# A change to a kernel

A Trainium2 kernel in Tile. Each change is traced through the code before it is run; then its result is given, and at the end why.

## The inputs

From the reference program:

~~~python
D_MODEL = 1024
BATCH = 1
SEQ = 1024
DEPTH = 1
DEC_BATCH = 8
DEC_SEQ = 16
PAST_LEN = 256
CHUNK = 64
D_CONV = 512
CONV_W = 3
RWKV_HEADS = 8
HEAD_DIM = 64
D_RWKV = RWKV_HEADS * HEAD_DIM
LORA_DECAY = 64
LORA_AAA = 64
LORA_GATE = 128
GN_EPS = 64e-5
OFF_RKV = 3 * D_CONV
OFF_GATE = OFF_RKV + 3 * D_RWKV
D_IN = OFF_GATE + 2 * D_MODEL
PEER_HEADS = 8
PEER_KEYS = 128
N_EXPERTS = PEER_KEYS * PEER_KEYS
PEER_QDIM = 256
PEER_HALF = PEER_QDIM // 2
PEER_TOPK = 16
PEER_BLOCK = 128
RMS_EPS = 1e-6
kernel_name = "hybrid_conv_rwkv7_peer_stream_step"
_drawn_inputs = setup_inputs
def setup_inputs(seed: int = 0) -> dict:
    key = jax.random.key(seed)
    ks = jax.random.split(key, 40)
    f32 = jnp.float32
    def nrm(k, shape, scale):
        return jax.random.normal(k, shape, f32) * scale
    L = DEPTH
    return {
        "x_prompt": nrm(ks[0], (BATCH, SEQ, D_MODEL), 1.0),
        "x_sample": nrm(ks[1], (DEC_BATCH, DEC_SEQ, D_MODEL), 1.0),
        "state_conv": nrm(ks[2], (L, DEC_BATCH, CONV_W - 1, D_CONV), 1.0),
        "state_shift": nrm(ks[3], (L, DEC_BATCH, D_MODEL), 1.0),
        "state_wkv": nrm(ks[4], (L, DEC_BATCH, RWKV_HEADS, HEAD_DIM, HEAD_DIM), 0.1),
        "norm1_g": 1.0 + nrm(ks[5], (L, D_MODEL), 0.02),
        "w_in": nrm(ks[6], (L, D_MODEL, D_IN), D_MODEL ** -0.5),
        "conv_w": nrm(ks[7], (L, CONV_W, D_CONV), 0.5),
        "mu_rkv": jax.random.uniform(ks[8], (L, 3 * D_RWKV), f32),
        "mu_wag": jax.random.uniform(ks[9], (L, 3, D_MODEL), f32),
        "w0": -1.0 + nrm(ks[10], (L, D_RWKV), 1.0),
        "w1": nrm(ks[11], (L, D_MODEL, LORA_DECAY), D_MODEL ** -0.5),
        "w2": nrm(ks[12], (L, LORA_DECAY, D_RWKV), 0.5 * LORA_DECAY ** -0.5),
        "a0": nrm(ks[13], (L, D_RWKV), 0.5),
        "a1": nrm(ks[14], (L, D_MODEL, LORA_AAA), D_MODEL ** -0.5),
        "a2": nrm(ks[15], (L, LORA_AAA, D_RWKV), 0.5 * LORA_AAA ** -0.5),
        "g1": nrm(ks[16], (L, D_MODEL, LORA_GATE), D_MODEL ** -0.5),
        "g2": nrm(ks[17], (L, LORA_GATE, D_RWKV), LORA_GATE ** -0.5),
        "k_k": 0.85 + nrm(ks[18], (L, D_RWKV), 0.05),
        "k_a": 1.0 + nrm(ks[19], (L, D_RWKV), 0.05),
        "r_k": nrm(ks[20], (L, RWKV_HEADS, HEAD_DIM), 0.1),
        "gn_w": 1.0 + nrm(ks[21], (L, D_RWKV), 0.02),
        "gn_b": nrm(ks[22], (L, D_RWKV), 0.02),
        "w_pa": nrm(ks[23], (L, D_CONV, D_MODEL), D_CONV ** -0.5),
        "w_pb": nrm(ks[24], (L, D_RWKV, D_MODEL), D_RWKV ** -0.5),
        "w_o": nrm(ks[25], (L, D_MODEL, D_MODEL), D_MODEL ** -0.5),
        "norm2_g": 1.0 + nrm(ks[26], (L, D_MODEL), 0.02),
        "peer_wq": nrm(ks[27], (L, D_MODEL, PEER_HEADS * PEER_QDIM), D_MODEL ** -0.5),
        "peer_keys": nrm(ks[28], (L, PEER_HEADS, 2, PEER_KEYS, PEER_HALF), PEER_HALF ** -0.5),
        "peer_u": nrm(ks[29], (L, N_EXPERTS, D_MODEL), D_MODEL ** -0.5),
        "peer_v": nrm(ks[30], (L, N_EXPERTS, D_MODEL), 0.5 * PEER_HEADS ** -0.5),
        "norm_f_g": 1.0 + nrm(ks[31], (D_MODEL,), 0.02),
    }
def setup_inputs(seed=0):
    import zlib
    import numpy as np
    out = dict(_drawn_inputs(seed))
    spreads = {}
    factors = {'k_k': 3.682, 'gn_w': 7.391, 'gn_b': 7.373, 'norm2_g': 4.754, 'norm_f_g': 2.898}
    for name, (base, spread) in spreads.items():
        noise = np.random.default_rng([zlib.crc32(name.encode()), seed]).standard_normal(out[name].shape)
        drawn = base * np.exp(spread * noise) if base else spread * noise
        out[name] = __import__('jax').numpy.asarray(drawn.astype(out[name].dtype))
    for name, factor in factors.items():
        out[name] = (out[name] * factor).astype(out[name].dtype)
    return out
~~~

## The kernel

This version passes the check below. Parts that the changes do not touch are left out, as marked.

~~~python
import itertools
import math
from contextlib import ExitStack
import concourse.bass as bass
import concourse.tile as tile
from concourse import mybir
from concourse._compat import with_exitstack
F32 = mybir.dt.float32
F32R = mybir.dt.float32r
BF = mybir.dt.bfloat16
I32 = mybir.dt.int32
U32 = mybir.dt.uint32
U16 = mybir.dt.uint16
AF = mybir.ActivationFunctionType
OP = mybir.AluOpType
AX = mybir.AxisListType
D = 1024
KB = D // 128
CDEC = math.exp(-0.5)
NEG = -3.0e38
PAIRS = [16 // (r + 1) for r in range(16)]
STARTS = [sum(PAIRS[:r]) for r in range(16)]
NCAND = sum(PAIRS)
GROUPS = [[0, 1, 2], [3, 4, 5], [6, 7, "S"]]
DENSE = [3, 4, 5, 6]
ND = len(DENSE) * 128
EG = 4
NPT = 8
NSL = 26
LAT = 350
AHEAD = 2
SPREAD = 20000
PACE_B, PACE_D = (1700, 1600, 2000), (2400, 2300, 2500)
NGT = 4
def _const_arrays():
    import numpy as np
    i = np.arange(128)
    s, t = i[:, None], i[None, :]
    p, t = s % 64, np.arange(64)[None]
    ms = [p < t, p <= t, (p < t) & (p // 16 == t // 16), (p <= t) & (p // 16 == t // 16)]
    for n in (16, 32):
        ms.append((p // (2 * n) == t // (2 * n)) & ((p // n) % 2 == 0) & ((t // n) % 2 == 1))
    ms.append(p // 16 == t // 16)
    t = i[None, :]
    reset_p = np.tile((np.arange(384) % 64 != 0)[None], (128, 1))
    reset_s = reset_p.copy()
    reset_s[:, 256:] = (np.arange(128) % 16 != 0)[None]
    rep = lambda v: np.tile(np.asarray(v)[None], (128, 1))
    seq = s % 64 // 16 == np.arange(4)[None]
    dst = np.diff(np.asarray(STARTS), prepend=0)
    j = np.arange(32)[None]
    parts = ms + [reset_p, reset_s, rep(STARTS), rep(dst), rep(np.arange(16)), seq, j == s % 32,
                  j // 16 == s % 32 // 16, j[:, :16] == s % 16, rep(i)]
    bf = np.concatenate([np.asarray(m).astype(np.float32) for m in parts], axis=1)
    f = np.eye(128, dtype=np.float32)
    return np.ascontiguousarray(bf), np.concatenate([f, (s // 64 == t // 64).astype(np.float32)], axis=1)
OFF_S = 2 * 64
OFF_LV, OFF_B16 = 4 * 64, 6 * 64
OFF_RST = 7 * 64
OFF_ST = OFF_RST + 768
OFF_SEQ = OFF_ST + 48
OFF_I32, OFF_H16, OFF_I16 = OFF_SEQ + 4, OFF_SEQ + 36, OFF_SEQ + 68
OFF_IOTA = OFF_I16 + 16
NBF = OFF_IOTA + 128
C_G1, C_G2 = 0, 8
C_CW = 16
C_MU = 28
C_W0, C_A0, C_KK, C_KA, C_GW, C_GB, C_RK = 40, 44, 48, 52, 56, 60, 64
C_MW = 68
NCOL = 92
@with_exitstack
def body(ctx, tc, A):
    nc = tc.nc
    S, G = nc.scalar, nc.gpsimd
    cst = ctx.enter_context(tc.tile_pool(name="cst", bufs=1))
    psv = ctx.enter_context(tc.tile_pool(name="psv", bufs=1, space=bass.MemoryType.PSUM))
    sp = ctx.enter_context(tc.tile_pool(name="sp", bufs=1))
    dram = ctx.enter_context(tc.tile_pool(name="dram", bufs=1, space=bass.MemoryType.DRAM))
    bctx = ExitStack()
    psum = bctx.enter_context(tc.tile_pool(name="psum", bufs=1, space=bass.MemoryType.PSUM))
    bp = bctx.enter_context(tc.tile_pool(name="bp", bufs=1))
    _c = [0]
    def T(pool, shape, dt=F32, tag=None, bufs=None):
        _c[0] += 1
        kw = {}
        if tag is not None:
            kw["tag"] = tag
        if bufs is not None:
            kw["bufs"] = bufs
        return pool.tile(shape, dt, name=f"{tag or 'c'}_{_c[0]}", **kw)
    class Tensor:
        def __init__(self):
            self.ns = 0.0
            self.last = None
            self.in_order = True
        def chain(self, ins):
            if self.in_order:
                behind(ins, self.last)
            self.last = ins
            return ins
        def matmul(self, out, lhsT, rhs, side=False, **kw):
            n = math.prod(rhs.shape[1:])
            if rhs.dtype == F32R:
                self.ns += max(n, 256) * 0.4225
            else:
                self.ns += max(n, 64) * 1.69 * max(lhsT.shape[1], 64) / 128
            ins = nc.tensor.matmul(out, lhsT, rhs, **kw)
            return ins if side else self.chain(ins)
        def transpose(self, *a, side=False):
            self.ns += 109
            ins = nc.tensor.transpose(*a)
            return ins if side else self.chain(ins)
    P = Tensor()
    class Vector:
        last = None
        def __getattr__(self, name):
            def issue(*a, **kw):
                self.last = getattr(nc.vector, name)(*a, **kw)
                return self.last
            return issue
    V = Vector()
    def behind(ins, anchor):
        if anchor is not None:
            tc.add_manual_dep(ins.ins, anchor.ins.name,
                              mybir.DependencyInfo(mybir.DependencyClass.NoSync, mybir.DependencyReason.DATA),
                              reason="order of emission")
    mains = [None, None]
    def mm_ps(shape=(128, 512)):
        return T(psum, list(shape), F32, "mm", 3)
    spare = [psum, "rk", 3]
    def rk_ps(shape=(128, 512)):
        return T(spare[0], list(shape), F32, spare[1], spare[2])
    def f32(ap):
        return ap.bitcast(F32)
    kbf = T(cst, [128, NBF], BF)
    G.dma_start(kbf, A["cbf"])
    kf = T(cst, [128, 256])
    nc.sync.dma_start(kf, A["cf"])
    ident, bones = kf[:, 0:128], kf[:, 128:256]
    cols = T(cst, [128, NCOL])
    nc.sync.dma_start(cols, A["cols"])
    w2a2 = T(bp, [128, 512])
    nc.scalar.dma_start(w2a2, A["w2a2"])
    g2t = T(bp, [128, 512])
    nc.scalar.dma_start(g2t, A["g2"])
    mhalf = T(cst, [128, 1])
    V.memset(mhalf, -0.5)
    half = T(cst, [128, 28])
    V.tensor_scalar(half[:, 0:12], cols[:, C_CW:C_CW + 12], 0.5, None, op0=OP.mult)
    V.tensor_scalar(half[:, 12:20], cols[:, C_W0:C_W0 + 8], 0.5, None, op0=OP.mult)
    V.tensor_scalar(half[:, 20:24], cols[:, C_KA:C_KA + 4], 0.5, None, op0=OP.mult)
    V.tensor_scalar(half[:, 24:28], cols[:, C_KA:C_KA + 4], -0.5, None, op0=OP.mult)
    brk = T(bp, [128, 4, 128])
    for hb in range(4):
        V.tensor_scalar(brk[:, hb], bones, cols[:, C_RK + hb:C_RK + hb + 1], None, op0=OP.mult)
    zlast = T(cst, [128, 12])
    V.memset(zlast, 0.0)
    llast = T(cst, [128, 2])
    V.memset(llast, 0.0)
    ulast = T(cst, [128, 4, 2])
    V.memset(ulast, 0.0)
    wkv = []
    for hb in range(4):
        wkv.append([T(bp, [128, 128]) for _ in range(2)])
        for t in wkv[hb]:
            G.memset(t, 0.0)
    cex = T(cst, [128, 32 * 32 + 32])
    G.memset(cex, 0.0)
    dt_d = T(dram, [len(DENSE), 128, 3, 128])
    c_d = T(dram, [len(DENSE), 4, 128, 128, 32])
    x2_d = T(dram, [9, 128, D])
    xn2_d = T(dram, [9, 128, D])
    xin = A["x"]
    yout = A["o_y"]
    def rstd_of(x):
        ss = T(sp, [128, 3], F32, "rstd", 4)
        for c in range(2):
            junk = T(spare[0], [128, 512], F32, spare[1], spare[2])
            S.activation(junk, x[:, c * 512:(c + 1) * 512], AF.Square, accum_out=ss[:, c:c + 1])
        V.tensor_tensor(ss[:, 0:1], ss[:, 0:1], ss[:, 1:2], op=OP.add)
        V.tensor_scalar(ss[:, 1:2], ss[:, 0:1], 1.0 / D, 1e-6, op0=OP.mult, op1=OP.add)
        G.tensor_tensor(ss[:, 2:3], ss[:, 1:2], mhalf, op=OP.pow)
        return ss[:, 2:3]
    def halves(raw):
        out = []
        for part in raw:
            h = T(bp, [128, 512], F32R, "wh", 3)
            S.activation(h, part, AF.Copy)
            lo = T(bp, [128, 512], F32R, "wl", 3)
            (G if out else V).tensor_tensor(lo, part, f32(h), op=OP.subtract)
            out.append((h, lo))
        return out
    def split_w(src):
        raw = []
        for c in range(2):
            r = T(bp, [128, 512], F32, "raw", 3)
            nc.sync.dma_start(r, src[:, c * 512:(c + 1) * 512])
            raw.append(r)
        return halves(raw)
    def split_x(x, tag, shape, bufs):
        h = T(bp, shape, F32R, tag, bufs)
        S.activation(h, x, AF.Copy)
        lo = T(bp, shape, F32R, tag, bufs)
        V.tensor_tensor(lo, x, f32(h), op=OP.subtract)
        return h, lo
    def proj_steps(ps, w, xs, n, kbs):
        xh, xl = xs
        kbs = list(kbs)
        for i, (kw, kx) in enumerate(kbs):
            wh, wl = w[kw // 4]
            o = kw % 4 * 128
            a, b = wh[:, o:o + 128], wl[:, o:o + 128]
            P.matmul(ps, a, xh(kx), start=i == 0, stop=False)
            P.matmul(ps, b, xh(kx), start=False, stop=False)
            P.matmul(ps, a, xl(kx), start=False, stop=i == len(kbs) - 1)
            yield
    def proj(*args):
        for _ in proj_steps(*args):
            pass
    def weave(mains, fill, flush=True):
        mains = list(mains)
        while mains:
            for m in list(mains):
                ns = next(m, "end")
                if ns == "end":
                    mains.remove(m)
                    continue
                yield
                end = P.ns + (LAT if ns is None else ns)
                while P.ns < end and next(fill, "end") != "end":
                    yield
        if flush:
            for _ in fill:
                yield
    def slot():
        return T(bp, [128, 392], F32, "sl", NSL)
    def base(g):
        tiles = GROUPS[g]
        smp = tiles[-1] == "S"
        npt = len([t for t in tiles if t != "S"]) * 128
        n = len(tiles) * 128
        ext = n + 8 if smp else n
        row0 = sum(len(q) for q in GROUPS[:g])
        last = g == len(GROUPS) - 1
        xh = T(bp, [128, KB, 392], F32R, "xT", 2)
        xl = T(bp, [128, KB, 392], F32R, "xT", 2)
        xs = []
        for j in range(len(tiles)):
            x = T(bp, [128, D], F32, "row", 3)
            nc.sync.dma_start(x, xin[(row0 + j) * 128:(row0 + j + 1) * 128])
            r = rstd_of(x)
            S.activation(x, x, AF.Copy, scale=r)
            xs.append(x)
        for kb in range(KB):
            ps = mm_ps()
            for j, x in enumerate(xs):
                P.transpose(ps[:, j * 128:(j + 1) * 128], x[:, kb * 128:(kb + 1) * 128], ident)
            S.activation(xh[:, kb, :n], ps[:, :n], AF.Copy, scale=cols[:, C_G1 + kb:C_G1 + kb + 1])
            V.scalar_tensor_tensor(xl[:, kb, :n], ps[:, :n], cols[:, C_G1 + kb:C_G1 + kb + 1],
                                   f32(xh[:, kb, :n]), op0=OP.mult, op1=OP.subtract)
        if smp:
            ss = T(bp, [128, KB, 8], F32, "shst", 1)
            nc.sync.dma_start(ss, A["state_shift"])
            S.activation(xh[:, :, n:n + 8], ss, AF.Copy)
            V.tensor_tensor(xl[:, :, n:n + 8], ss, f32(xh[:, :, n:n + 8]), op=OP.subtract)
        if last:
            sh = T(bp, [128, KB, 9], F32, "shout", 1)
            V.tensor_tensor(sh[:, :, 0:1], f32(xh[:, :, npt - 1:npt]), f32(xl[:, :, npt - 1:npt]), op=OP.add)
            V.tensor_tensor(sh[:, :, 1:9], f32(xh[:, :, npt + 15:n:16]), f32(xl[:, :, npt + 15:n:16]), op=OP.add)
            nc.sync.dma_start(A["o_shift"], sh)
        full = [(k, k) for k in range(KB)]
        nt = len(tiles)
        def to_tokens(ps, x):
            for j in range(nt):
                P.transpose(ps[:, j * 128:(j + 1) * 128], x[:, j * 128:(j + 1) * 128], ident)
        def X(m):
            return (lambda k: xh[:, k, :m]), (lambda k: xl[:, k, :m])
        def win(blk):
            return split_w(A["w_in"][blk])
        def shift_add(dst, cur, prev, lastcol, op):
            V.tensor_tensor(dst[:, 1:n], prev[:, 0:n - 1], cur[:, 1:n], op=op)
            V.tensor_tensor(dst[:, 0:1], lastcol, cur[:, 0:1], op=op)
            if smp:
                V.tensor_tensor(dst[:, npt:n:16], prev[:, n:n + 8], cur[:, npt:n:16], op=op)
            if not last:
                V.tensor_copy(lastcol, prev[:, npt - 1:npt])
        yield
        lor = []
        for b in range(2):
            raw = T(bp, [128, 1024], F32, "row", 3)
            nc.sync.dma_start(raw, A["lora1"][b])
            wb = T(bp, [128, 1024], F32, "row", 3)
            r3 = raw.rearrange("p (k c) -> p k c", k=KB)
            b3 = wb.rearrange("p (k c) -> p k c", k=KB)
            parts = ((0, 64, 0), (64, 128, 1)) if b == 0 else ((0, 128, 2),)
            for c0, c1, m in parts:
                mu = cols[:, C_MW + 8 * m:C_MW + 8 * m + 8]
                V.tensor_tensor(b3[:, :, c0:c1], r3[:, :, c0:c1],
                                mu[:, :, None].to_broadcast([128, KB, c1 - c0]), op=OP.mult)
            V.tensor_tensor(raw, raw, wb, op=OP.subtract)
            psb = mm_ps()
            proj(psb[:, :ext], halves((wb[:, 0:512], wb[:, 512:])), X(ext), ext, full)
            psa = mm_ps()
            proj(psa[:, :n], halves((raw[:, 0:512], raw[:, 512:])), X(n), n, full)
            yb = slot()
            S.activation(yb[:, :ext], psb[:, :ext], AF.Copy)
            t1 = slot()
            shift_add(t1, psa, yb, llast[:, b:b + 1], OP.add)
            if b == 0:
                S.activation(t1[0:64, :n], t1[0:64, :n], AF.Tanh)
            else:
                S.activation(t1[:, :n], t1[:, :n], AF.Tanh, scale=0.5)
                V.tensor_scalar(t1[:, :n], t1[:, :n], 0.5, 0.5, op0=OP.mult, op1=OP.add)
            lor.append(t1)
            yield
        tl, sgt = lor
        chunks = (slice(0, 64), slice(64, 128))
        def heads(hb):
            zs = []
            for q in range(3):
                blk = 12 + 4 * q + hb
                ps = mm_ps()
                yield from proj_steps(ps[:, :ext], win(blk), X(ext), ext, full)
                z = slot()
                S.activation(z[:, :ext], ps[:, :ext], AF.Copy)
                d = slot()
                ci = 4 * q + hb
                shift_add(d, z, z, zlast[:, ci:ci + 1], OP.subtract)
                V.scalar_tensor_tensor(d[:, :n], d[:, :n], cols[:, C_MU + ci:C_MU + ci + 1], z[:, :n],
                                       op0=OP.mult, op1=OP.add)
                zs.append(d)
            rkv[hb] = zs
        def early(hb):
            r, k, v = rkv[hb]
            cs = slice(hb * 128, (hb + 1) * 128)
            ps = rk_ps()
            P.matmul(ps[:, :n], w2a2[0:64, cs], tl[0:64, :n], start=True, stop=True)
            sg = slot()
            S.activation(sg[:, :n], ps[:, :n], AF.Tanh, scale=0.5, bias=half[:, 12 + hb:13 + hb])
            S.activation(sg[:, :n], sg[:, :n], AF.Copy, scale=0.5, bias=0.5)
            ps = rk_ps()
            P.matmul(ps[:, :n], w2a2[64:128, cs], tl[64:128, :n], start=True, stop=True)
            a = slot()
            S.activation(a[:, :n], ps[:, :n], AF.Tanh, scale=0.5, bias=half[:, 16 + hb:17 + hb])
# ... lines 345 to 464 left out
            def blocks(lhs, rhs, k):
                ps = rk_ps((128, 2 * nt, 64))
                for h in range(k):
                    for c in chunks:
                        P.matmul(ps[c, h], lhs[c, h], rhs(c, h), start=True, stop=True)
                return ps[:, 0:k]
            def transposed(src, k):
                dst = T(bp, [128, 2 * nt, 64], F32, "mt", 4)
                for h0 in range(0, k, 4):
                    h1 = min(k, h0 + 4)
                    ps = rk_ps((128, 4, 128))
                    for h in range(h0, h1):
                        P.transpose(ps[0:64, h - h0], src[:, h], ident)
                    S.activation(dst[0:64, h0:h1], ps[0:64, 0:h1 - h0, 0:64], AF.Copy)
                    V.tensor_copy(dst[64:128, h0:h1], ps[0:64, 0:h1 - h0, 64:128])
                return dst
# ... lines 481 to 504 left out
                def scored(ps, q, c, state):
                    cr = chunks[c]
                    for hh, hs in enumerate(chunks):
                        P.matmul(ps[cr, hs], sc[:, 2 * j + hh, c, q], uv[:, c, hs], start=hh == 0, stop=False)
                    P.matmul(ps[cr, 0:128], *state, start=False, stop=True)
                def solved(ps, c):
                    cr = chunks[c]
                    for hh, hs in enumerate(chunks):
                        P.matmul(ps[cr, hs], mj[cr, hh], rs[cr, hs], start=True, stop=True)
# ... lines 514 to 635 left out
        def gates(d):
            gts[d] = []
            for q in range(2):
                ps = mm_ps()
                yield from proj_steps(ps[:, :n], win(24 + 8 * q + d), X(n), n, full)
                gtile = slot()
                S.activation(gtile[:, :n], ps[:, :n], AF.Tanh, scale=0.5)
                gts[d].append(gtile)
# ... lines 644 to 686 left out
        for j, x2 in enumerate(x2s):
            nc.sync.dma_start(x2_d[row0 + j], x2)
            r = rstd_of(x2)
            S.activation(x2, x2, AF.Copy, scale=r)
            nc.sync.dma_start(xn2_d[row0 + j], x2)
            yield
        qh = T(bp, [128, KB, 392], F32R, "xT", 2)
        ql = T(bp, [128, KB, 392], F32R, "xT", 2)
        for kb in range(KB):
            ps = mm_ps()
            for j, x in enumerate(x2s):
                P.transpose(ps[:, j * 128:(j + 1) * 128], x[:, kb * 128:(kb + 1) * 128], ident)
            S.activation(qh[:, kb, :n], ps[:, :n], AF.Copy, scale=cols[:, C_G2 + kb:C_G2 + kb + 1])
            V.scalar_tensor_tensor(ql[:, kb, :n], ps[:, :n], cols[:, C_G2 + kb:C_G2 + kb + 1],
                                   f32(qh[:, kb, :n]), op0=OP.mult, op1=OP.subtract)
        yield
        vals = [T(sp, [128, 16, 16], F32, "vals", 3) for _ in tiles]
        idxs = [T(sp, [128, 16, 16], U16, "idxs", 3) for _ in tiles]
        def top(hp, q):
            kt_ = T(bp, [128, 128], F32, "keys", 2)
            nc.sync.dma_start(kt_, A["keys"][hp])
            ps = rk_ps()
            for j in range(len(tiles)):
                P.matmul(ps[:, j * 128:(j + 1) * 128], q[:, j * 128:(j + 1) * 128], kt_, start=True, stop=True)
            sc = slot()
            S.activation(sc[:, :n], ps[:, :n], AF.Copy)
            for j in range(len(tiles)):
                s_ = sc[:, j * 128:(j + 1) * 128]
                va, vb = vals[j][:, hp, 0:8], vals[j][:, hp, 8:16]
                V.max(va, s_)
                V.max_index(idxs[j][:, hp, 0:8], va, s_)
                V.match_replace(out=s_, in_to_replace=va, in_values=s_, imm_value=NEG)
                V.max(vb, s_)
                V.max_index(idxs[j][:, hp, 8:16], vb, s_)
        for hp in range(16):
            ps = mm_ps()
            w = split_w(A["peer_wq"][hp])
            for i, _ in enumerate(proj_steps(ps[:, :n], w, ((lambda k: qh[:, k, :n]), (lambda k: ql[:, k, :n])), n,
                                             full)):
                if i == 3 and hp:
                    top(hp - 1, q)
            q = slot()
            S.activation(q[:, :n], ps[:, :n], AF.Copy)
            yield
        top(15, q)
        for j in range(len(tiles)):
            route_q.append((row0 + j, vals[j], idxs[j]))
    def route(row, vals, idxs):
        v4 = vals.rearrange("p (h two) k -> p h two k", two=2)
        cand = T(sp, [128, 8, NCAND], F32, "cand", 1)
        s1, s2 = v4[:, :, 0, :], v4[:, :, 1, :]
        for r, n in enumerate(PAIRS[:5]):
            V.tensor_tensor(cand[:, :, STARTS[r]:STARTS[r] + n], s1[:, :, r:r + 1].to_broadcast([128, 8, n]),
                            s2[:, :, 0:n], op=OP.add)
# ... lines 741 to 747 left out
        for h in range(8):
            V.max(sc[:, h, 0:8], cand[:, h])
            V.max_index(pos[:, h, 0:8], sc[:, h, 0:8], cand[:, h])
            V.match_replace(out=cand[:, h], in_to_replace=sc[:, h, 0:8], in_values=cand[:, h], imm_value=NEG)
            V.max(sc[:, h, 8:16], cand[:, h])
            V.max_index(pos[:, h, 8:16], sc[:, h, 8:16], cand[:, h])
        yield 8000 if row == 0 else SPREAD
        posf = T(sp, [128, 128], BF, "posf", 1)
        V.tensor_copy(posf, pos.rearrange("p h k -> p (h k)"))
# ... lines 757 to 760 left out
        V.tensor_copy(d1[:, :, 0:1], i4[:, :, 0, 0:1])
        V.tensor_tensor(d1[:, :, 1:16], i4[:, :, 0, 1:16], i4[:, :, 0, 0:15], op=OP.subtract)
        stc = kbf[:, OFF_ST:OFF_ST + 16]
        dst = kbf[:, OFF_ST + 16:OFF_ST + 32]
        iot = kbf[:, OFF_ST + 32:OFF_ST + 48]
        i12 = T(sp, [128, 3, 128], F32, "i12", 1)
        for q in range(4):
            ks, hs = slice(32 * q, 32 * q + 32), slice(2 * q, 2 * q + 2)
            pf = posf[:, ks]
            ge = T(sp, [128, 32, 16], BF, "lk", 2)
            V.tensor_tensor(ge, pf[:, :, None].to_broadcast([128, 32, 16]),
                            stc[:, None, :].to_broadcast([128, 32, 16]), op=OP.is_ge)
            pr = T(sp, [128, 32, 16], BF, "lk", 2)
            V.tensor_tensor(pr.rearrange("p (h k) r -> p h k r", h=2), ge.rearrange("p (h k) r -> p h k r", h=2),
                            d1[:, hs, None, :].to_broadcast([128, 2, 16, 16]), op=OP.mult)
            V.tensor_reduce(i12[:, 0, ks], pr, axis=AX.X, op=OP.add)
            V.tensor_tensor(pr, ge, dst[:, None, :].to_broadcast([128, 32, 16]), op=OP.mult)
            V.tensor_reduce(i12[:, 1, ks], pr, axis=AX.X, op=OP.add)
            r2 = T(sp, [128, 32], BF, "r2", 1)
            V.tensor_tensor(r2, pf, i12[:, 1, ks], op=OP.subtract)
            V.tensor_tensor(ge, r2[:, :, None].to_broadcast([128, 32, 16]),
                            iot[:, None, :].to_broadcast([128, 32, 16]), op=OP.is_equal)
            V.tensor_tensor(pr.rearrange("p (h k) r -> p h k r", h=2), ge.rearrange("p (h k) r -> p h k r", h=2),
                            i4[:, hs, 1, None, :].to_broadcast([128, 2, 16, 16]), op=OP.mult)
            V.tensor_reduce(i12[:, 1, ks], pr, axis=AX.X, op=OP.add)
        yield 8000 if row == 0 else SPREAD
        gate = T(sp, [128, 8, 16], F32, "gate", 3)
        V.tensor_tensor(gate, sc, sc[:, :, 0:1].to_broadcast([128, 8, 16]), op=OP.subtract)
        S.activation(gate, gate, AF.Exp)
        sm = T(sp, [128, 8], F32, "gsum", 1)
        V.tensor_reduce(sm, gate, axis=AX.X, op=OP.add)
        V.reciprocal(sm, sm)
        V.tensor_tensor(gate, gate, sm[:, :, None].to_broadcast([128, 8, 16]), op=OP.mult)
        ps = rk_ps()
        if row in DENSE:
            for q, src in enumerate((i12[:, 0], i12[:, 1], gate.rearrange("p h k -> p (h k)"))):
                P.transpose(ps[:, q * 128:(q + 1) * 128], src, ident, side=True)
            dt = T(sp, [128, 3, 128], F32, "dT", 1)
            S.activation(dt, ps[:, 0:384].rearrange("p (a b) -> p a b", a=3), AF.Copy)
            nc.sync.dma_start(dt_d[DENSE.index(row)], dt)
        else:
            V.scalar_tensor_tensor(i12[:, 2], i12[:, 0], 128.0, i12[:, 1], op0=OP.mult, op1=OP.add)
            ei = T(sp, [128, 128], I32, "ei", 3)
            V.tensor_copy(ei, i12[:, 2])
            P.transpose(ps[:, 0:128], i12[:, 2], ident, side=True)
            et = T(sp, [128, 128], I32, "et", 3)
            V.tensor_copy(et, ps[:, 0:128])
            sparse_q.append((row, ei, et, gate))
        yield 8000 if row == 0 else SPREAD
    def sparse_u(row, ei, et, gate):
        xn = T(sp, [128, D], F32, "xn", 1)
        nc.sync.dma_start(xn, xn2_d[row])
        n2bc = T(sp, [128, D], F32, "gt", NGT)
        nc.sync.dma_start(n2bc, A["norm2_g"].partition_broadcast(128))
        V.tensor_tensor(xn, xn, n2bc, op=OP.mult)
        hu = T(sp, [128, 128], F32, "hu", 3)
        for k in range(128):
# ... lines 818 to 820 left out
            behind(V.scalar_tensor_tensor(ug, ug, 1.0, xn, op0=OP.mult, op1=OP.mult, accum_out=hu[:, k:k + 1]),
                   mains[0])
            yield
        sparse_v_q.append((row, hu, et, gate))
    def sparse_v(row, hu, et, gate):
        S.activation(hu, hu, AF.Gelu_apprx_tanh)
        V.tensor_tensor(hu, hu, gate.rearrange("p h k -> p (h k)"), op=OP.mult)
        ps = rk_ps()
        P.transpose(ps[:, 0:128], hu, ident, side=True)
        ct_ = T(sp, [128, 128], F32, "hu", 3)
        V.tensor_copy(ct_, ps[:, 0:128])
        pv = T(psv, [128, D], F32, "sv", 1)
        cw = cex[:, :1024].rearrange("p (a t w) -> p a t w", a=2, w=32)
        c4 = ct_.rearrange("p (c b t) -> p c b t", c=4, b=2)
        for hc, i in ((a, b) for a in range(2) for b in range(32)):
            if i % 16 == 0:
                V.tensor_copy(cw[:, :, :, 31], c4[:, 2 * hc:2 * hc + 2, i // 16])
            for c in range(2):
                t = 64 * hc + 32 * c + i
                vg = T(sp, [128, D], F32, "gt", NGT)
                G.indirect_dma_start(out=vg, out_offset=None, in_=A["peer_v"],
                                     in_offset=bass.IndirectOffsetOnAxis(ap=et[:, t:t + 1], axis=0))
                lo = 32 * (16 * c + i % 16) + 31 - i
                for hf in range(2):
                    q = 32 * (2 * hc + c)
                    behind(P.matmul(pv[q:q + 32, hf * 512:(hf + 1) * 512], cex[:, lo:lo + 32],
                                    vg[:, hf * 512:(hf + 1) * 512], start=i == 0, stop=i == 31, side=True), mains[1])
                yield
        y = T(sp, [128, D], F32, "gt", NGT)
        nc.sync.dma_start(y, x2_d[row])
        for hf in range(2):
            V.tensor_tensor(y[:, hf * 512:(hf + 1) * 512], pv[:, hf * 512:(hf + 1) * 512],
                            y[:, hf * 512:(hf + 1) * 512], op=OP.add)
        finish(row, y)
        yield
    def finish(row, y):
        r = rstd_of(y)
        nfbc = T(sp, [128, D], F32, "gt", NGT)
        nc.sync.dma_start(nfbc, A["norm_f_g"].partition_broadcast(128))
        V.scalar_tensor_tensor(y, y, r, nfbc, op0=OP.mult, op1=OP.mult)
        nc.scalar.dma_start(yout[row * 128:(row + 1) * 128], y)
    def dense():
        nd = len(DENSE)
        cctx = ExitStack()
        cp = cctx.enter_context(tc.tile_pool(name="cp", bufs=1))
        acc = T(dp, [128, nd, D], F32, "acc", 1)
        xth = T(dp, [128, KB, ND], F32R, "xth", 1)
        xtl = T(dp, [128, KB, ND], F32R, "xtl", 1)
        for j, row in enumerate(DENSE):
            nc.scalar.dma_start(acc[:, j], x2_d[row])
            xr = T(cp, [128, D], F32, "xr", 1)
            nc.sync.dma_start(xr, xn2_d[row])
            for q in range(2):
                ps = T(pd, [128, 4, 128], F32, "po", 4)
                for i in range(4):
                    o = (4 * q + i) * 128
                    P.transpose(ps[:, i], xr[:, o:o + 128], ident)
                ts = slice(j * 128, j * 128 + 128)
                for i in range(4):
                    kb = 4 * q + i
                    g2 = cols[:, C_G2 + kb:C_G2 + kb + 1]
                    S.activation(xth[:, kb, ts], ps[:, i], AF.Copy, scale=g2)
                    V.scalar_tensor_tensor(xtl[:, kb, ts], ps[:, i], g2, f32(xth[:, kb, ts]),
                                           op0=OP.mult, op1=OP.subtract)
            yield
        iota = T(cp, [128, 128], F32, "iota", 1)
        V.tensor_copy(iota, kbf[:, OFF_IOTA:OFF_IOTA + 128])
        for j in range(nd):
            dt = T(cp, [128, 3, 128], F32, "dt", 2)
            nc.sync.dma_start(dt, dt_d[j])
            for tg in range(4):
                ct = T(cp, [128, 128, 32], F32, "ct", 2)
                for t4 in range(8):
                    ps = T(pd, [128, 4, 128], F32, "po", 4)
                    for i in range(4):
                        t = 32 * tg + 4 * t4 + i
                        o2 = T(cp, [128, 128], F32, "oh", 6)
                        (G if i % 2 else V).tensor_scalar(o2, iota, dt[:, 1, t:t + 1], None, op0=OP.is_equal)
                        o1 = T(cp, [128, 128], F32, "oh", 6)
                        V.tensor_scalar(o1, iota, dt[:, 0, t:t + 1], dt[:, 2, t:t + 1],
                                        op0=OP.is_equal, op1=OP.mult)
                        P.matmul(ps[:, i], o2, o1, start=True, stop=True)
                    S.activation(ct[:, :, 4 * t4:4 * t4 + 4].rearrange("p a t -> p t a"), ps, AF.Copy)
                    if t4 % 4 == 3:
                        yield
                nc.sync.dma_start(c_d[j, tg], ct)
        cctx.close()
        dm = ctx.enter_context(tc.tile_pool(name="dm", bufs=1))
        def out_half(eg, hf, ps_):
            po = [T(pd, [128, 512], F32, "po", 4) for _ in range(nd)]
            for c in range(EG):
                raw = T(dm, [128, 512], F32, "vr", 3)
                nc.scalar.dma_start(raw, A["peer_v"][(eg * EG + c) * 128:(eg * EG + c + 1) * 128,
                                                     hf * 512:(hf + 1) * 512])
                h = T(dm, [128, 512], F32R, "vh", 4)
                S.activation(h, raw, AF.Copy)
                lo = T(dm, [128, 512], F32R, "vl", 4)
                V.tensor_tensor(lo, raw, f32(h), op=OP.subtract)
                ph, pl = ps_[c]
                for j in range(nd):
                    ts = slice(j * 128, j * 128 + 128)
                    P.matmul(po[j], ph[:, ts], h, start=c == 0, stop=False)
                    P.matmul(po[j], ph[:, ts], lo, start=False, stop=False)
                    P.matmul(po[j], pl[:, ts], h, start=False, stop=c == EG - 1)
            for j in range(nd):
                V.tensor_tensor(acc[:, j, hf * 512:(hf + 1) * 512], po[j], acc[:, j, hf * 512:(hf + 1) * 512],
                                op=OP.add)
        prev = None
        for eg in range(128 // EG):
            cc = T(dp, [128, 4 * nd, EG, 32], F32, "cc", 2)
            nc.sync.dma_start(cc, c_d[:, :, :, EG * eg:EG * eg + EG, :].rearrange("j g p a t -> p (j g) a t"))
            cur = []
            for c in range(EG):
                raw = T(dm, [128, D], F32, "ur", 2)
                nc.sync.dma_start(raw, A["u_t"][eg * EG + c])
                h = T(dm, [128, D], F32R, "uh", 2)
                S.activation(h, raw, AF.Copy)
                lo = T(dm, [128, D], F32R, "ul", 2)
                V.tensor_tensor(lo, raw, f32(h), op=OP.subtract)
                ps = T(pd, [128, ND], F32, "ph", 2)
                for kb in range(KB):
                    ks = slice(kb * 128, kb * 128 + 128)
                    P.matmul(ps, h[:, ks], xth[:, kb], start=kb == 0, stop=False)
                    P.matmul(ps, lo[:, ks], xth[:, kb], start=False, stop=False)
                    P.matmul(ps, h[:, ks], xtl[:, kb], start=False, stop=kb == KB - 1)
                g = T(dm, [128, ND], F32, "ge", 2)
                S.activation(g, ps, AF.Gelu_apprx_tanh)
                V.tensor_tensor(g.rearrange("p (g t) -> p g t", t=32), g.rearrange("p (g t) -> p g t", t=32),
                                cc[:, :, c], op=OP.mult)
                ph = T(dm, [128, ND], F32R, "ph", 2 * EG)
                S.activation(ph, g, AF.Copy)
                pl = T(dm, [128, ND], F32R, "pl", 2 * EG)
                V.tensor_tensor(pl, g, f32(ph), op=OP.subtract)
                cur.append((ph, pl))
                if prev is not None and c % 2 == 1:
                    out_half(eg - 1, c // 2, prev)
                yield
            prev = cur
        for hf in range(2):
            out_half(128 // EG - 1, hf, prev)
            yield
        for j, row in enumerate(DENSE):
            finish(row, acc[:, j])
            yield
    def side():
        while True:
            first = sparse_u(*sparse_q.pop(0)) if sparse_q else None
            second = sparse_v(*sparse_v_q.pop(0)) if sparse_v_q else None
            if first is None and second is None:
                return
            while first or second:
                if second and next(second, "end") == "end":
                    second = None
                if second:
                    yield 0 if first else 1
                if first and next(first, "end") == "end":
                    first = None
                if first:
                    yield 0 if second else 2
    state = [None, 0.0]
    def run(main, pace):
        for _ in main:
            mains[:] = V.last, P.last
            while state[1] < P.ns:
                if state[0] is None:
                    if not (sparse_q or sparse_v_q):
                        state[1] = P.ns
                        break
                    state[0] = side()
                kind = next(state[0], "end")
                if kind == "end":
                    state[0] = None
                else:
                    state[1] += pace[kind]
    def routes():
        while route_q:
            yield from route(*route_q.pop(0))
    sparse_q, sparse_v_q, route_q = [], [], []
    run(base(0), PACE_B)
    for g in range(1, len(GROUPS)):
        run(weave([routes()], base(g)), PACE_B)
    bctx.close()
    pd = ctx.enter_context(tc.tile_pool(name="pd", bufs=1, space=bass.MemoryType.PSUM))
    dp = ctx.enter_context(tc.tile_pool(name="dp", bufs=1))
    spare[:] = [pd, "ph", 2]
    P.in_order = False
    run(weave([routes()], dense()), PACE_D)
    for _ in itertools.chain(state[0] or (), side()):
        pass
def kernel(**inputs):
    import numpy as np
    import concourse.bacc as bacc
    from concourse.bass_utils import run_bass_kernel_spmd
    I = {k: np.asarray(v) for k, v in inputs.items()}
    ct = np.ascontiguousarray
    def blocks(w, nb):
        k = w.shape[0]
        return ct(w.reshape(k // 128, 128, nb, 128).transpose(2, 1, 0, 3).reshape(nb, 128, k))
    def col(v, n):
        return v.reshape(n, 128).T
    cbf, cf = _const_arrays()
    colv = [col(I["norm1_g"][0], 8), col(I["norm2_g"][0], 8)]
# ... lines 1023 to 1029 left out
    arrays = {
# ... lines 1031 to 1045 left out
        "peer_u": I["peer_u"][0],
        "u_t": I["peer_u"][0].reshape(128, 128, 8, 128).transpose(0, 3, 2, 1).reshape(128, 128, D),
        "peer_v": I["peer_v"][0],
        "cbf": cbf,
# ... lines 1050 to 1052 left out
    outs = {"o_y": (1152, D), "o_shift": (128, 8, 9), "o_wkv_p": (128, 4, 64), "o_wkv_s": (128, 4, 8, 64),
            "o_conv_p": (128, 4, 2), "o_conv_s": (128, 4, 8, 2)}
    nc = bacc.Bacc("TRN2", target_bir_lowering=False, num_devices=1)
    aps = {k: nc.dram_tensor(k, v.shape, mybir.dt.from_np(v.dtype), kind="ExternalInput").ap()
           for k, v in arrays.items()}
    for k, s in outs.items():
        aps[k] = nc.dram_tensor(k, s, F32, kind="ExternalOutput").ap()
    with tile.TileContext(nc, schedule_with_timeline_sim=True) as tc:
        body(tc, aps)
    r = run_bass_kernel_spmd(nc, [arrays], core_ids=[0]).results[0]
# ... lines 1063 to 1067 left out
    cs = r["o_conv_s"].transpose(2, 3, 1, 0).reshape(1, 8, 2, 512)
    return (ct(y[:1024]).reshape(1, 1024, D), ct(y[1024:]).reshape(8, 16, D), ct(cp), ct(sh[0]).reshape(1, 1, D),
            ct(wp), ct(cs), ct(sh[1:]).reshape(1, 8, D), ct(ws))
~~~

## The check

Each version is built for the chip and then run in the instruction-level simulator with its race detector on. The run must end, and the outputs must be finite and agree with the reference within bounds. A version can fail by a data race, a semaphore race, a deadlock, NaN or inf, wrong values, a read of memory that it has not written, or a refusal by the build. The simulator fills memory that was never written with NaN and refuses most reads of bytes that still belong to an earlier tile. Tile gives a tile its slot at its first write; tiles of one tag take their slots in the order in which the code first writes them, while other ready work may be reordered; a deadlock over slots is found when the kernel is built.

## Change 1, to the kernel above

~~~diff
--- before.py
+++ after.py
@@ -32,6 +32,7 @@
 SPREAD = 20000
 PACE_B, PACE_D = (1700, 1600, 2000), (2400, 2300, 2500)
 NGT = 4
+NZ, LEAD, LEADSTEP, HLAT, VB = 25, 20, 4, 1500, 4
 def _const_arrays():
     import numpy as np
     i = np.arange(128)
@@ -863,11 +864,9 @@
         nd = len(DENSE)
         cctx = ExitStack()
         cp = cctx.enter_context(tc.tile_pool(name="cp", bufs=1))
-        acc = T(dp, [128, nd, D], F32, "acc", 1)
         xth = T(dp, [128, KB, ND], F32R, "xth", 1)
         xtl = T(dp, [128, KB, ND], F32R, "xtl", 1)
         for j, row in enumerate(DENSE):
-            nc.scalar.dma_start(acc[:, j], x2_d[row])
             xr = T(cp, [128, D], F32, "xr", 1)
             nc.sync.dma_start(xr, xn2_d[row])
             for q in range(2):
@@ -885,7 +884,7 @@
             yield
         iota = T(cp, [128, 128], F32, "iota", 1)
         V.tensor_copy(iota, kbf[:, OFF_IOTA:OFF_IOTA + 128])
-        for j in range(nd):
+        def gates_of(j):
             dt = T(cp, [128, 3, 128], F32, "dt", 2)
             nc.sync.dma_start(dt, dt_d[j])
             for tg in range(4):
@@ -901,20 +900,45 @@
                                         op0=OP.is_equal, op1=OP.mult)
                         P.matmul(ps[:, i], o2, o1, start=True, stop=True)
                     S.activation(ct[:, :, 4 * t4:4 * t4 + 4].rearrange("p a t -> p t a"), ps, AF.Copy)
-                    if t4 % 4 == 3:
-                        yield
+                    if t4 % 2 == 1:
+                        yield HLAT
                 nc.sync.dma_start(c_d[j, tg], ct)
+        gs = {}
+        def hidden():
+            for k in range(128):
+                raw = T(dp, [128, D], F32, "ur", 2)
+                nc.sync.dma_start(raw, A["u_t"][k])
+                h = T(dp, [128, D], F32R, "uh", 2)
+                S.activation(h, raw, AF.Copy)
+                lo = T(dp, [128, D], F32R, "ul", 2)
+                V.tensor_tensor(lo, raw, f32(h), op=OP.subtract)
+                ps = T(pd, [128, ND], F32, "ph", 2)
+                for kb in range(KB):
+                    ks = slice(kb * 128, kb * 128 + 128)
+                    P.matmul(ps, h[:, ks], xth[:, kb], start=kb == 0, stop=False)
+                    P.matmul(ps, lo[:, ks], xth[:, kb], start=False, stop=False)
+                    P.matmul(ps, h[:, ks], xtl[:, kb], start=False, stop=kb == KB - 1)
+                g = T(dp, [128, ND], F32, "z", NZ)
+                S.activation(g, ps, AF.Gelu_apprx_tanh)
+                gs[k] = g
+                yield
+        hid = hidden()
+        lead = itertools.islice(hid, LEAD)
+        yield from weave([itertools.chain(*[gates_of(j) for j in range(nd)])], lead)
         cctx.close()
         dm = ctx.enter_context(tc.tile_pool(name="dm", bufs=1))
+        acc = T(dm, [128, nd, D], F32, "acc", 1)
+        for j, row in enumerate(DENSE):
+            nc.scalar.dma_start(acc[:, j], x2_d[row])
         def out_half(eg, hf, ps_):
             po = [T(pd, [128, 512], F32, "po", 4) for _ in range(nd)]
             for c in range(EG):
                 raw = T(dm, [128, 512], F32, "vr", 3)
                 nc.scalar.dma_start(raw, A["peer_v"][(eg * EG + c) * 128:(eg * EG + c + 1) * 128,
                                                      hf * 512:(hf + 1) * 512])
-                h = T(dm, [128, 512], F32R, "vh", 4)
+                h = T(dm, [128, 512], F32R, "vh", VB)
                 S.activation(h, raw, AF.Copy)
-                lo = T(dm, [128, 512], F32R, "vl", 4)
+                lo = T(dm, [128, 512], F32R, "vl", VB)
                 V.tensor_tensor(lo, raw, f32(h), op=OP.subtract)
                 ph, pl = ps_[c]
                 for j in range(nd):
@@ -927,29 +951,19 @@
                                 op=OP.add)
         prev = None
         for eg in range(128 // EG):
-            cc = T(dp, [128, 4 * nd, EG, 32], F32, "cc", 2)
+            cc = T(dm, [128, 4 * nd, EG, 32], F32, "cc", 2)
             nc.sync.dma_start(cc, c_d[:, :, :, EG * eg:EG * eg + EG, :].rearrange("j g p a t -> p (j g) a t"))
             cur = []
             for c in range(EG):
-                raw = T(dm, [128, D], F32, "ur", 2)
-                nc.sync.dma_start(raw, A["u_t"][eg * EG + c])
-                h = T(dm, [128, D], F32R, "uh", 2)
-                S.activation(h, raw, AF.Copy)
-                lo = T(dm, [128, D], F32R, "ul", 2)
-                V.tensor_tensor(lo, raw, f32(h), op=OP.subtract)
-                ps = T(pd, [128, ND], F32, "ph", 2)
-                for kb in range(KB):
-                    ks = slice(kb * 128, kb * 128 + 128)
-                    P.matmul(ps, h[:, ks], xth[:, kb], start=kb == 0, stop=False)
-                    P.matmul(ps, lo[:, ks], xth[:, kb], start=False, stop=False)
-                    P.matmul(ps, h[:, ks], xtl[:, kb], start=False, stop=kb == KB - 1)
-                g = T(dm, [128, ND], F32, "ge", 2)
-                S.activation(g, ps, AF.Gelu_apprx_tanh)
+                k = eg * EG + c
+                if len(gs) < min(128, k + 1 + max(0, LEAD - LEADSTEP * k // 4)):
+                    next(hid, None)
+                g = gs[k]
                 V.tensor_tensor(g.rearrange("p (g t) -> p g t", t=32), g.rearrange("p (g t) -> p g t", t=32),
                                 cc[:, :, c], op=OP.mult)
-                ph = T(dm, [128, ND], F32R, "ph", 2 * EG)
+                ph = T(dp, [128, ND], F32R, "z", NZ)
                 S.activation(ph, g, AF.Copy)
-                pl = T(dm, [128, ND], F32R, "pl", 2 * EG)
+                pl = T(dp, [128, ND], F32R, "z", NZ)
                 V.tensor_tensor(pl, g, f32(ph), op=OP.subtract)
                 cur.append((ph, pl))
                 if prev is not None and c % 2 == 1:
~~~

### Trace

1. Hunks in order.
- New constants: NZ=25, LEAD=20, LEADSTEP=4, HLAT=1500, VB=4.
- `acc` and its loads leave pool `dp`; they reappear in pool `dm` after `cctx.close()`.
- The gate build becomes the generator `gates_of(j)`, which yields HLAT on every odd `t4`.
- New generator `hidden()` allocates "ur", "uh" and "ul" (2 each) from `dp`, PSUM "ph" (2) from `pd`, and its result `g` under tag "z" (25 slots). It stores `gs[k]`.
- `lead = itertools.islice(hid, LEAD)` is woven with the gate builds.
- Tags "vh" and "vl" take VB, still 4.
- In the expert loop `cc` moves to `dm`, `g` comes from `gs[k]`, and `ph` and `pl` move from tags of 8 slots each to the shared tag "z".

2. PSUM. `psv` holds one [128,1024] F32 tile, two banks. `pd` holds "po" 4 and "ph" 2, one bank each. The total is 8 banks of 8, and no tag grew. The hidden group is 24 matmuls into one tile: `start=kb == 0` on the first, `stop=kb == KB - 1` on the last. The Gelu reads after that. "po" tiles lie in other banks, so `gates_of` groups running between hidden groups clear no bits of theirs; the Trainium skill says a first matmul clears its own bank on the quadrants it writes. Nothing wrong here.

3. Does every `gs[k]` exist before `g = gs[k]`? `hidden` sets `gs[k] = g` before its yield, so 20 pulls leave k=0..19. `weave` has `flush=True`, so `for _ in fill` drains whatever of the islice the gates did not pull, and the islice does not pull a 21st. In the expert loop the test is `len(gs) < min(128, k + 1 + max(0, LEAD - LEADSTEP * k // 4))`. Since `LEADSTEP * k // 4` is 4k//4 = k, the target is:
- k=0: 0+1+20 = 21; 20 < 21, so one pull, and len becomes 21.
- k=1: 1+1+19 = 21; no pull. The same target holds up to k=20: 20+1+0 = 21, and gs[20] exists.
- k=21: 22; one pull, gs[21] exists.
- k=127: min(128,128); one pull, gs[127] exists.
No KeyError arises.

4. Moved reads. `acc` is loaded from `x2_d[row]` after the gates; those rows were stored in `base`, and DRAM tiles carry dependencies. `cc` reads `c_d`, which every `gates_of` store writes before the weave ends. `dm` opens after `cctx.close()`, when all gate generators are exhausted, so no later allocation uses `cp`. `xth` and `xtl` are written before `hidden` starts. Every byte has a writer ahead of its reader.

5. Operands. `ph` is F32R in tag "z" and `g` is F32; both are [128,512], 2048 bytes, so one slot size fits. The V, S and matmul forms are those of the removed block, with SBUF and PSUM operands: `g` is written by a ScalarE Gelu from PSUM, `ph` by a ScalarE copy, `pl` by a VectorE subtract with two SBUF inputs from partition 0. These are legal placements.

6. Space, per partition. `dp`: xth and xtl 32768, ur/uh/ul 24576, z 25×2048 = 51200; sum 108544. `dm`: acc 16384, vr 6144, vh and vl 16384, cc 16384; sum 55296. Together 163840. Formerly `dp` was 65536 and `dm` 83968, together 149504, so growth is 14336. The Trainium skill puts usable SBUF near 208 KiB, 212992 bytes, leaving 49152 for `cst` and `sp`. The printed `sp` tags come to roughly 39 KiB and `cst` to about 9 KiB, but several `sp` tiles stand in left-out lines of `route` and `sparse_u`. The exact total cannot be formed. It is close; this stays open.

7. Slots of "z": do 25 suffice in the order of first writes? The lifetimes come first. `g` of k is last read by `V.tensor_tensor(pl, g, f32(ph), op=OP.subtract)`, so it frees only once pl(k) has been written. `ph` and `pl` of a group are read by `out_half(eg - 1, c // 2, prev)`, called at c=1 and c=3 of the next group; the second half reads them again, so they free after that.

8. First trips, counting live tiles:
- Lead plus the k=0 pull: g0..g20 are written, 21 live.
- k=0: ph0 makes 22, pl0 makes 23; g0 frees, 22.
- k=1: ph1 23, pl1 24; g1 frees, 23.
- k=2: ph2 24, pl2 25, exactly full; g2 frees, 24.
- k=3: ph3 25, full. pl3 needs a 26th.
At that point the holders are g3..g20 (18), ph0..ph3 (4) and pl0..pl2 (3): 25 in all.

9. Can any holder free before pl3 gets its slot? g3 waits for pl3's own write. g4..g20 wait for pl4..pl20, which are first written after pl3 in the same tag. ph0..ph3 and pl0..pl2 wait for `out_half(0, 0)` and `out_half(0, 1)`; in eg=0, `prev` is None, so neither is issued there. The eg=1 calls come after ph4, pl4, ph5 and pl5 in code order, and even if moved forward, their c=3 matmuls read `pl` of k=3 and `acc` reductions follow. Could `out_half` for c=0 alone free ph0? Its last read is in half 1, which needs "po" tiles of a second round; those need half 0's accumulators evacuated, which needs c=3, hence pl3. So every route leads back to pl3.

10. Is the count dependent on timing? The k=0 pull is code order, not schedule: g20 is first written before ph0. Gelus for g0..g20 cannot be delayed behind pl3 because the tag order is fixed. The cycle therefore holds on every schedule. Even without g20, pl3 would just fit at 25, and then g4..g19 (16) plus 8 would be 24 at k=4, so pl4 would be the one stuck. Tag "z" at 25 does not cover a lead of 20 with two groups of ph/pl in hand.

11. Remaining place: `side()` shares `pd` "ph" through `rk_ps` with hidden tiles; each is read promptly by a copy or Gelu into its destination, so that ring alone adds no cycle.

12. Weighing. The certain fault is the slot cycle at pl3 in the first expert group: pl3 waits for a slot whose every holder waits on pl3 or on tiles behind it. It should show as the build finding a deadlock over slots. The only rival is a refusal for SBUF space, near the limit but not provable from the printed lines. The forecast is a deadlock.

Verdict before the run: it deadlocks (chance of passing: 3 in 100).

### Result

The version deadlocked.

~~~text
DeadlockException: Deadlock detected!
Tile xn_5805_24827 (needed by I-24828, InstDMACopy from kernel.py::813) is waiting for a slot of tag 'xn' of pool 'sp' (bufs=1); all of that tag's slots are held by xn_3676_16984.
Tile et_5003_22472 (needed by I-22473, InstTensorCopy from kernel.py::119) is waiting for a slot of tag 'et' of pool 'sp' (bufs=3); all of that tag's slots are held by et_1476_6714, et_1764_7985, et_4626_21274.
Tile uh_5934_25440 (needed by I-25441, InstActivation from kernel.py::912) is waiting for a slot of tag 'uh' of pool 'dp' (bufs=2); all of that tag's slots are held by uh_5893_25224, uh_5924_25386.
Tile ur_5974_25651 (needed by I-25652, InstDMACopy from kernel.py::910) is waiting for a slot of tag 'ur' of pool 'dp' (bufs=2); all of that tag's slots are held by ur_5933_25438, ur_5965_25602.
Tile gt_5698_24345 (needed by I-24348, InstDMACopy from kernel.py::842) is waiting for a slot of tag 'gt' of pool 'sp' (bufs=4); all of that tag's slots are held by gt_5694_24323, gt_5695_24329, gt_5696_24334, gt_5697_24340.
Tile z_5672_24229 (needed by I-24230, InstTensorTensor from kernel.py::119) is waiting for a slot of tag 'z' of pool 'dp' (bufs=25); all of that tag's slots are held by z_4327_20155, z_4354_20251, z_4385_20364, z_4411_20457, z_4438_20556, z_4468_20702, z_4495_20801, z_4521_20894, z_4564_21049, z_4591_21145, z_4618_21244, z_4649_21351, z_4676_21450, z_4705_21553, z_4734_21697, z_4760_21790, z_4787_21889, z_5662_24198, z_5663_24201, z_5664_24203, z_5667_24217, z_5668_24219, z_5669_24222, z_5670_24224, z_5671_24227.
Tile po_5703_24361 (needed by I-24371, InstMatmult from kernel.py::108) is waiting for a slot of tag 'po' of pool 'pd' (bufs=4); all of that tag's slots are held by po_5678_24243, po_5679_24244, po_5680_24245, po_5681_24246.
[cut]
~~~

## Trying a fix

Steps 8 and 9 found this. `z_5672`, the InstTensorTensor, is pl3. Its 25 holders are g3..g19 (`z_4327` to `z_4787`), g20 (`z_5662`), and ph0..ph3 with pl0..pl2 (`z_5663` to `z_5671`). A repair must also cover pl7: LEAD=20 needs 30 slots there, LEAD=15 needs 25.

~~~diff
--- before.py
+++ after.py
@@ -33,5 +33,5 @@
 PACE_B, PACE_D = (1700, 1600, 2000), (2400, 2300, 2500)
 NGT = 4
-NZ, LEAD, LEADSTEP, HLAT, VB = 25, 20, 4, 1500, 4
+NZ, LEAD, LEADSTEP, HLAT, VB = 25, 15, 4, 1500, 4
 def _const_arrays():
     import numpy as np
~~~

In code order pl3 finds g3..g15 and eight ph/pl, 21 tiles. The peak is pl7, with g7..g15 and two groups of eight: exactly 25. Afterwards `out_half(0, 1)` frees group 0, and later peaks are 21 and 17. Every `gs[k]` still exists. No byte is added, whereas 30 slots would cost 10240 more. The remaining risk is the tight SBUF total with the left-out tiles, or a fault that the deadlock hid; passing is likely. Chance of passing: 85 in 100.

The patched version passed the check.

The run confirms that 25 slots of "z" suffice with LEAD=15, and that the space total is accepted unchanged; the patched version was not run on a chip. The patch cures the fault for the check. It gives up five of the 20 results made ahead; the pull at k=0 adds one in both versions. In code order no slot is spare at pl7. The 30 and 25 slots that the try names as needed at pl7 are counts in code order, which are enough but are not shown to be necessary: `out_half(0, 0)` and `out_half(0, 1)` read only ph0..ph3 and pl0..pl3, so once pl3 is written they may run ahead of pl7 and free that group. No run here tests a LEAD from 16 to 19 with 25 slots.

## Why change 1 failed

The rule is that Tile gives a slot at a tile's first write, in code order within a tag. It comes from the check's text. Other ready work may be reordered, so a reader that comes later in the code can still free a slot, but only if it does not itself need the waiting tile or one behind it in the same tag. Here every holder's last reader needs pl3 or such a tile.

Before the change no tile of one kind could take the slots of another. `g` had tag "ge" with 2 slots and was made in the trip that used it, and `ph` and `pl` had 2 * EG = 8 slots each, exactly two groups of four.

On a chip. The build stops while the instructions are being ordered, so no program exists and nothing reaches a chip.

The trace in hindsight. Steps 7 to 9 decided it, and they hold: the count reaches 25 at ph3, with pl3 as the 26th.

Three details do not hold. Step 6, "roughly 39 KiB": the printed `sp` tags sum to 38,352 bytes, about 37.5 KiB. Step 11, "each is read promptly by a copy or Gelu": `junk` in `rstd_of` also takes "ph" slots and is only written, by a Square with `accum_out`; nothing reads it. Step 10, "so pl4 would be the one stuck": that does not follow. Without g20, pl3 is written, and both halves of `out_half` for group 0 can then run ahead of pl4 and free slots. The message shows such a move: `po_5678` to `po_5681`, the accumulators of `out_half(0, 0)`, already hold their slots while pl3, and so pl4 and pl5, are unwritten.

The space doubt of step 6 is settled by the run. The patched version keeps `dp` plus `dm` at 163,840 bytes, and the build accepted it.

To carry over. When prefetched results share a tag with later tiles whose release needs a still later consumer, count live slots through the first trips, including the trip where that consumer is skipped and the one just before it first frees a group, and compare the peak with the tag's slots. In straight code, as here, with no Tile `If` or loop blocks, a peak that fits in code order is safe for that tag taken alone. Where it does not fit, ask of each holder whether its last reader can run without the waiting tile and those behind it; if none can, it is a deadlock.
